# Encoder step with convolution, recurrence and gated delta-rule branches

A Trainium2 kernel in Tile, and a series of changes to it. Each change is traced through the code, then its result is given.

The kernel keeps the token matrix on chip as a high part `xh` and a low part `xl` and runs `Job` objects, each of which multiplies it, or another `rhs`, by one block of 128 weight columns. In `run` a `Job` accumulates three products over eight k tiles in PSUM for each of three chunks of 352 tokens and hands every chunk to its `evict` function. Between product groups `bg()` advances generators in `Queue` objects, which emit the short convolutions, the long convolution and the delta-rule work in between the matmuls. Tiles share slots by tag, for instance six for `ev`, and recorded accesses to a tile order its readers and writers across engines. Later phases multiply pairs of weight blocks with seven half-size products (`Pair`) and combine the branches through DRAM scratch.

## The inputs

The reference program's inputs, by name, type and shape:

~~~text
x_prompt: float32 [1, 1024, 1024]
x_sample: float32 [1, 32, 1024]
state_conv_a: float32 [1, 1, 2, 1024]
state_conv_b: float32 [1, 1, 3, 1024]
state_lru: float32 [1, 1, 1024]
state_conv_c: float32 [1, 1, 30, 1024]
state_conv_d: float32 [1, 1, 3, 3072]
state_delta: float32 [1, 1, 8, 128, 128]
ln_in_g: float32 [1024]
ln_in_b: float32 [1024]
w_in: float32 [1, 1024, 17424]
b_gate: float32 [1, 4, 1024]
a_conv_w: float32 [1, 3, 1024]
b_conv_w: float32 [1, 4, 1024]
b_conv_b: float32 [1, 1024]
b_wx: float32 [1, 8, 128, 128]
b_bx: float32 [1, 8, 128]
b_wa: float32 [1, 8, 128, 128]
b_ba: float32 [1, 8, 128]
b_lambda: float32 [1, 1024]
c_conv_w: float32 [1, 31, 1024]
c_conv_b: float32 [1, 1024]
c_ln_g: float32 [1, 1024]
c_ln_b: float32 [1, 1024]
d_conv_w: float32 [1, 4, 3072]
d_a_log: float32 [1, 8]
d_dt_bias: float32 [1, 8]
d_norm_g: float32 [1, 128]
w_branch: float32 [1, 4, 1024, 1024]
w_out: float32 [1, 1024, 1024]
ln_g: float32 [1, 1024]
ln_b: float32 [1, 1024]
~~~

## The kernel

This version passes the check below. Parts that the changes do not touch are left out, as marked.

~~~python
from contextlib import ExitStack
import numpy as np
import concourse.bass as bass
import concourse.tile as tile
from concourse import mybir
from concourse._compat import with_exitstack
F32 = mybir.dt.float32
F32R = mybir.dt.float32r
AF = mybir.ActivationFunctionType
OP = mybir.AluOpType
PSUM = bass.MemoryType.PSUM
DRAM = bass.MemoryType.DRAM
D = 1024
KT = 8
TP = 1024
TS = 32
T = TP + TS
NCH = 3
CW = 352
H = 8
ALPHA = 2.0 ** 0.25
LN_EPS = 1e-5
RMS_EPS = 1e-6
L2_EPS = 1e-6
OFF_A = 0
OFF_B = 4 * D
OFF_C = 6 * D
OFF_D = 9 * D
OFF_DZ = 12 * D
OFF_DA = 13 * D
OFF_G = OFF_DA + 16
M_A, M_B, M_C, M_D, M_DZ, M_G, M_AB = 0, 32, 48, 72, 96, 104, 136
NM = 137
_COLS = [("ln_in_g", 8, 1), ("ln_in_b", 8, 1), ("a_w", 8, 3), ("b_w", 8, 4), ("b_b", 8, 1), ("bx", 8, 1),
         ("ba", 8, 1), ("lam", 8, 1), ("c_w", 8, 31), ("c_b", 8, 1), ("c_g", 8, 1), ("c_bb", 8, 1),
         ("d_w", 24, 4), ("d_g", 1, 1), ("bg", 32, 1), ("lru", 8, 1), ("h_a", 8, 2), ("h_b", 8, 3), ("h_d", 24, 3)]
COL = {}
NCOL = 0
# ... lines 39 to 42 left out
def encoder_step(ctx: ExitStack, tc: tile.TileContext, I, O):
    nc = tc.nc
    act, dve, pool, pe, sp = nc.scalar, nc.vector, nc.gpsimd, nc.tensor, nc.sync
    const = ctx.enter_context(tc.tile_pool(name="const", bufs=1))
    wk = ctx.enter_context(tc.tile_pool(name="wk", bufs=2))
    wpool = ctx.enter_context(tc.tile_pool(name="wp", bufs=2))
    evp = ctx.enter_context(tc.tile_pool(name="evp", bufs=6, side="right"))
    xstack = ctx.enter_context(ExitStack())
    xpool = xstack.enter_context(tc.tile_pool(name="xp", bufs=1))
    banks = ctx.enter_context(ExitStack())
    PS = {}
    def psum(mm, aux_):
        banks.close()
        PS["mm"] = banks.enter_context(tc.tile_pool(name="mm", bufs=mm, space=PSUM))
        PS["aux"] = banks.enter_context(tc.tile_pool(name="aux", bufs=aux_, space=PSUM))
    psum(5, 3)
    def mmt():
        return PS["mm"].tile([128, 512], F32, name="mm")
    dram = ctx.enter_context(tc.tile_pool(name="scratch", bufs=1, space=DRAM))
    def aux(shape=(128, 4, 128)):
        return PS["aux"].tile(list(shape), F32, name="aux")
    cols = const.tile([128, NCOL], F32)
    ident = const.tile([128, 128], F32)
    rows = const.tile([128, 2, 8], F32)
    def bcast(src, n, m):
        return bass.AP(tensor=src.tensor, offset=src.offset, ap=[[0, 128], [m, n], [1, m]])
    def col(name, t, i=0):
        c0, k = COL[name]
        j = c0 + t * k + i
        return cols[:, j:j + 1]
    def colr(name, t):
        c0, k = COL[name]
        return cols[:, c0 + t * k:c0 + (t + 1) * k]
    st_a = const.tile([128, 2, 8, 2], F32)
    st_b = const.tile([128, 2, 8, 3], F32)
    st_d = const.tile([128, 2, 24, 3], F32)
    st_c = const.tile([128, 9, 8, 6], F32)
    st_l = const.tile([128, 2, 8], F32)
    xh = xpool.tile([128, KT, T], F32R)
    xl = xpool.tile([128, KT, T], F32R)
    d_x = dram.tile([9, 128, D], F32)
    d_gc = dram.tile([72, 128], F32)
    d_ab = dram.tile([128, 4096], F32)
    d_x2 = dram.tile([64, 4096], F32)
    d_yt = dram.tile([128, 4096], F32)
    d_abs = dram.tile([8, 1024], F32)
    d_yts = dram.tile([8, 1024], F32)
    d_a = dram.tile([18, 64, 4, 64], F32)
    d_t = [dram.tile([8, 128, T], F32, name=f"d_t{n}") for n in range(4)]
    d_z = [dram.tile([8, 128, T], F32, name=f"d_z{n}") for n in range(4)]
    d_gate = dram.tile([32, 128, T], F32)
    d_cp = dram.tile([8, 128, 1116], F32)
    d_bx = dram.tile([8, 128, T], F32)
    d_g = {n: dram.tile([18, 128, 4, 128], F32, name=f"d_{n}") for n in ("k", "qd", "ke", "r", "pt")}
    d_mr = dram.tile([18, 128], F32)
    d_mix = dram.tile([8, 128, T], F32)
    def tok(t):
        return (128 if t < 8 else TS), slice(t * 128, t * 128 + (128 if t < 8 else TS))
    def ev():
        return evp.tile([128, T], F32, name="ev")
    def cs(c):
        return slice(c[0], c[0] + c[1])
    chunks = [(i * CW, CW) for i in range(NCH)]
    early_chunks = [(0, 256), (256, 256), (512, 256), (768, 288)]
    queues = {}
    PARTS = 3
    class Queue:
        def __init__(self, rate, phase):
            self.rate, self.phase, self.acc, self.items = rate / PARTS, phase, phase, []
        def step(self):
            if not self.items:
                self.acc = self.phase
                return
            self.acc += self.rate
            while self.acc >= 0.999 and self.items:
                self.acc -= 1.0
                if next(self.items[0], self) is self:
                    self.items.pop(0)
        def drain(self):
            while self.items:
                for _ in self.items.pop(0):
                    pass
    def queue(name, rate, phase=0.0):
        queues[name] = Queue(rate, phase)
        return queues[name]
    def bg():
        for q in queues.values():
            q.step()
    def wsplit(src, p=None):
        p = p or wpool
        raw = wpool.tile([128, KT, 128], F32, name="wr")
        sp.dma_start(raw, src)
        hi = p.tile([128, KT, 128], F32R, name="wh", bufs=2 if p is wpool else 3)
        act.copy(hi, raw)
        lo = p.tile([128, KT, 128], F32R, name="wl", bufs=2 if p is wpool else 3)
        dve.tensor_sub(lo, raw, hi.bitcast(F32))
        return hi, lo
    def wsplit_ab(src, p=None):
        raw = wpool.tile([128, KT, 128], F32, name="wr")
        sp.dma_start(raw, src)
        hi = wpool.tile([128, KT, 128], F32R, name="wh")
        act.copy(hi, raw)
        dve.tensor_sub(hi[:, :, 16:32], raw[:, :, 0:16], hi[:, :, 0:16].bitcast(F32))
        return hi, None
    class Job:
        def __init__(self, src, evict, done=None, rhs=None, split=wsplit, before=None, kouter=False):
            self.src, self.evict, self.done, self.rhs, self.split = src, evict, done, rhs or XR, split
            self.before, self.kouter, self.w, self.bg = before, kouter, None, False
        def load(self, p=None):
            if self.w is None:
                self.w = self.split(self.src, p)
        def products(self):
            hi, lo = self.w
            if lo is None:
                return ((hi, 0), (hi, 1))
            return ((hi, 0), (hi, 1), (lo, 0))
        def chunk(self, c):
            ps = mmt()
            todo = [(w, self.rhs[r], k) for w, r in self.products() for k in range(KT)]
            for n, (w, r, k) in enumerate(todo):
                pe.matmul(ps[:, :c[1]], lhsT=w[:, k, :], rhs=r(k)[:, cs(c)], start=(n == 0), stop=(n == len(todo) - 1))
                if n % KT == KT - 1 and n < len(todo) - 1 and self.bg:
                    bg()
            self.evict(c, ps[:, :c[1]])
            if self.bg:
                bg()
        def all_chunks(self):
            pss = [mmt() for _ in range(NCH)]
            todo = [(w, self.rhs[r], k) for k in range(KT) for w, r in self.products()]
            for n, (w, r, k) in enumerate(todo):
                for ps, c in zip(pss, chunks):
                    pe.matmul(ps[:, :c[1]], lhsT=w[:, k, :], rhs=r(k)[:, cs(c)], start=(n == 0), stop=(n == len(todo) - 1))
            for ps, c in zip(pss, chunks):
                self.evict(c, ps[:, :c[1]])
    XR = (lambda k: xh[:, k, :], lambda k: xl[:, k, :])
    def run(jobs, after=None):
        for i, j in enumerate(jobs):
            j.load()
            nxt = jobs[i + 1] if i + 1 < len(jobs) else after
            if nxt is not None:
                nxt.load()
            if j.before:
                j.before()
            if j.kouter:
                j.all_chunks()
            else:
                j.bg = True
                for c in chunks:
                    j.chunk(c)
            if j.done:
                j.done()
    def layer_stats(small, xt, r):
        st = small.tile([128, 2, 6], F32, name="bnst")
        for i in range(2):
            dve.bn_stats(st[r, i], xt[r, i * 512:(i + 1) * 512])
        mv = small.tile([128, 2], F32, name="mv")
        dve.bn_aggr(mv[r], st[r])
        rs = small.tile([128, 1], F32, name="rs")
# ... lines 201 to 203 left out
        v = small.tile([128, 2], F32, name="nw")
# ... lines 205 to 209 left out
    def pieces(c):
        return ((0, c[1], 0),) if sum(c) < T else ((0, c[1] - TS, 0), (c[1] - TS, TS, 1))
    def pad_tile(K1, hist, p, name):
        t = p.tile([128, 1116 if K1 == 30 else 1062], F32, name=name, bufs=2)
        pool.memset(t[:, 0:K1], 0.0)
        if K1 == 30:
            sp.dma_start(t[:, K1 + 1024:2 * K1 + 1024], hist)
        else:
            pool.tensor_copy(t[:, K1 + 1024:2 * K1 + 1024], hist)
        return t
    def pad_at(t, K1, c, o, n, late):
        a = c[0] + o + K1 * (1 + late)
        return t[:, a:a + n]
    def new_state(dst, i, t, K1):
        pool.tensor_copy(dst[:, 0, i, :], t[:, 1024:1024 + K1])
        pool.tensor_copy(dst[:, 1, i, :], t[:, 1056 + K1:1056 + 2 * K1])
    def conv(pad, K, name, ci, out, bias, acc):
        K1 = K - 1
        W = 1056 + K1
        acc = acc[:, 0:W]
        act.activation(acc, pad[:, 0:W], AF.Identity, scale=col(name, ci, 0), bias=bias)
        for i in range(1, K1):
            yield
            dve.scalar_tensor_tensor(acc, pad[:, i:i + W], col(name, ci, i), acc, op0=OP.mult, op1=OP.add)
        yield
        for a, o, n in ((0, 0, 1024), (K1 + 1024, 1024, 32)):
            dve.scalar_tensor_tensor(out[:, o:o + n], pad[:, a + K1:a + K1 + n], col(name, ci, K1), acc[:, a:a + n], op0=OP.mult, op1=OP.add)
    def short(pad, K, name, ci, out, then):
        acc = p1.tile([128, 1062], F32, name="acc", bufs=1)
        yield from conv(pad, K, name, ci, out, 0.0, acc)
        then()
    def short_conv(pad, K, name, ci, out, bias=0.0, p=None, accn="accc"):
        acc = (p or wk).tile([128, 1062], F32, name=accn, bufs=1)
        for _ in conv(pad, K, name, ci, out, bias, acc):
            pass
    p1c = ctx.enter_context(ExitStack())
    p1 = p1c.enter_context(tc.tile_pool(name="p1", bufs=2))
    sm = p1c.enter_context(tc.tile_pool(name="sm", bufs=1))
    tri = sm.tile([128, 2, 128], F32)
    upper, ones = tri[:, 0], tri[:, 1]
    def softplus(out, x, shape):
        t, s, z = (sm.tile(shape, F32, name=n) for n in ("sp_t", "sp_s", "sp_z"))
# ... lines 252 to 264 left out
    def ab_job():
        def evict(c, ps):
            if c[0] == 0:
                abT[0] = ev()
            act.copy(abT[0][:32, cs(c)], ps[0:32])
        return Job(I["w_in"][M_AB], evict, decays, split=wsplit_ab)
    ab = sm.tile([128, 9, 16], F32)
    beta, ga, gc, eks, egc, kss, qss, cb, c1, c2, eq = (
        sm.tile([128, 9, 8], F32, name=n) for n in ("beta", "ga", "gc", "eks", "egc", "kss", "qss", "cb", "c1", "c2", "eq"))
    gend = sm.tile([128, 9, 8], F32)
    def decays():
# ... lines 276 to 289 left out
        nea = sm.tile([128, 9, 8], F32, name="sp_s")[:, 0]
# ... lines 291 to 314 left out
    qkv_t = {}
    def qkv_job(j, h, early=False):
        i = j * 8 + h
        s = {}
        def evict(c, ps):
            if c[0] == 0:
                s["p"] = pad_tile(3, colr("h_d", i), wk if early else p1, "padc" if early else "pad")
            for o, n, late in pieces(c):
                act.copy(pad_at(s["p"], 3, c, o, n, late), ps[:, o:o + n])
        def done():
            new_state(st_d, i, s["p"], 3)
            o = ev()
            def then():
                qkv_t[j, h] = o
                if j == 2:
                    for i in (1, 0, 2):
                        act.activation(qkv_t[i, h], qkv_t[i, h], AF.Silu)
                    qa.items.append(gdn_a(h))
            qt.items.append(short(s["p"], 4, "d_w", i, o, then))
        return Job(I["w_in"][M_D + i], evict, done)
    def bc(a, n=128):
        return a[:, :, None].to_broadcast([a.shape[0], a.shape[1], n])
    def gt(name, bufs=1):
        return POOL[-1].tile([128, 4, 128], F32, name=name, bufs=bufs)
    POOL = []
    stage = ExitStack()
    def next_stage(name):
        stage.close()
        POOL.append(stage.enter_context(tc.tile_pool(name=name, bufs=1)))
    def gdn_a(h):
        hg, h4 = divmod(h, 4)
        kT, qT, vT = (qkv_t.pop((j, h)) for j in (1, 0, 2))
        for _ in range(3 if h == 0 else 0):
            yield
        groups = [(0, 4, 128), (4, 4, 128), (8, 1, TS)]
        kqh, kql = (POOL[-1].tile([128, 8, 2, 128], F32R, name=n) for n in ("kqh", "kql"))
        for i, t in enumerate((kT, qT)):
            v = t[:, 0:TP].rearrange("p (c n) -> p c n", c=8)
            act.copy(kqh[:, :, i], v)
            dve.tensor_sub(kql[:, :, i], v, kqh[:, :, i].bitcast(F32))
            yield
        def put(name, t, c0, n, L, p=128):
            dst = d_g[name][hg * 9 + c0:hg * 9 + c0 + n, :p, h4, :L]
            sp.dma_start(dst.rearrange("c p n -> p c n"), t)
        def tv(t, c0, n, L):
            return t[:, c0 * 128:c0 * 128 + n * L].rearrange("p (c n) -> p c n", c=n)
        for c0, n, L in groups:
            put("k", tv(kT, c0, n, L), c0, n, L)
            cr = slice(c0, c0 + n)
            junk = gp.tile([128, 128], mybir.dt.bfloat16, name="junk")
            for src, dst in ((kT, kss), (qT, qss)):
                ps = aux()
                for c in range(n):
                    pe.transpose(ps[:L, c, :], tv(src, c0, n, L)[:, c, :], ident)
                for c in range(n):
                    act.activation(junk[:L], ps[:L, c, :], AF.Square, accum_out=dst[:L, c0 + c, h:h + 1])
                if src is kT:
                    ke = gt("st", 2)
                    dve.tensor_mul(ke[:L, :n], ps[:L, :n], bc(eks[:L, cr, h]))
                    put("ke", ke[:L, :n], c0, n, 128, L)
                yield
        r2 = gp.tile([128, 9], F32, name="r2")
# ... lines 377 to 379 left out
        dve.scalar_tensor_tensor(c2[:, :, h], cb[:, :, h], -1.0, egc[:, :, h], op0=OP.mult, op1=OP.mult)
        act.activation(r2, r2, AF.Sqrt)
        dve.tensor_mul(c1[:, :, h], r2, beta[:, :, h])
        for c0, n, L in groups:
            cr = slice(c0, c0 + n)
            Gb = gt("Gb")
            src = d_gc[c0 * 8 + h:c0 * 8 + h + 1, 0:L]
            sp.dma_start(Gb[:, :n, :L], bass.AP(tensor=src.tensor, offset=src.offset, ap=[[0, 128], [8 * 128, n], [1, L]]))
            E = gt("E", 1)
            for c in range(n):
                dve.tensor_scalar(E[:L, c, :L], Gb[:L, c, :L], gc[:L, c0 + c, h:h + 1], None, op0=OP.subtract)
            act.activation(E[:L, :n, :L], E[:L, :n, :L], AF.Abs)
            act.activation(E[:L, :n, :L], E[:L, :n, :L], AF.Exp, scale=-1.0)
            EU = gt("EU")
            pool.affine_select(EU[:L, :n, :L], E[:L, :n, :L], pattern=[[0, n], [1, L]], compare_op=OP.is_ge, fill=0.0, base=0, channel_multiplier=-1)
            act.activation(Gb[:, :n, :L], Gb[:, :n, :L], AF.Exp)
            dve.tensor_mul(Gb[:, :n, :L], Gb[:, :n, :L], tv(qT, c0, n, L))
            put("qd", Gb[:, :n, :L], c0, n, L)
            ps = aux()
            for c in range(n):
                pe.transpose(ps[:L, c, :], tv(vT, c0, n, L)[:, c, :], ident)
            R = gt("st", 2)
            dve.tensor_mul(R[:L, :n], ps[:L, :n], bc(c1[:L, cr, h]))
            put("r", R[:L, :n], c0, n, 128, L)
            yield
            A = gt("st", 2)
            PT = gt("st", 2)
            def decayed(ps, step, c, m):
                for i in range(m):
                    dve.scalar_tensor_tensor(A[:L, c + i, :L], ps[:L, i * step, :L], cb[:L, c0 + c + i, h:h + 1], E[:L, c + i, :L], op0=OP.mult, op1=OP.mult)
                dve.tensor_mul(PT[:L, c:c + m, :L], ps[:L, 1:4:step, :L][:, :m], EU[:L, c:c + m, :L])
# ... lines 411 to 435 left out
    def eliminate(a, x, tmp, N):
        P = a.shape[0]
# ... lines 438 to 450 left out
    def base():
        a = POOL[-1].tile([128, 64, 64], F32, name="ba")
        x = POOL[-1].tile([128, 64, 64], F32, name="bx")
        tmp = POOL[-1].tile([128, 1024], F32, name="bt")
# ... lines 455 to 468 left out
    def base_s():
        a = POOL[-1].tile([128, 32, 32], F32, name="sa")[:8]
        x = POOL[-1].tile([128, 32, 32], F32, name="sx")[:8]
        tmp = POOL[-1].tile([128, 256], F32, name="st")[:8]
        sp.dma_start(a, d_abs.rearrange("p (i j) -> p i j", i=32))
        yield from eliminate(a, x, tmp, 32)
        dve.tensor_copy(a, x.rearrange("p i j -> p j i"))
        sp.dma_start(d_yts.rearrange("p (i j) -> p i j", i=32), a)
        qi.items.append(inverses_s())
        qs.items.append(states(0, [8]))
        qs.items.append(states(1, [8]))
    XY = []
    nxy = [0]
    inv_t = {}
    def next_xy():
        nxy[0] += 1
        return XY[nxy[0] % 2]
    def load_g(name, hg, c, bufs, p=128, L=128):
        t = gt("l_" + name, bufs)
        sp.dma_start(t[:p, :, :L], d_g[name][hg * 9 + c, :p, :, :L])
        return t
    def inverses(hg):
        for c in range(8):
            while len(inv_t) >= 2:
                yield
            X, Y = next_xy()
# ... lines 495 to 499 left out
            A = POOL[-1].tile([128, 4, 64], F32, name="l_a")
# ... lines 501 to 506 left out
            Q = POOL[-1].tile([128, 4, 64], F32, name="Q")
# ... lines 508 to 515 left out
    def inverses_s():
        for hg in range(2):
            while len(inv_t) >= 2:
                yield
            _, Y = next_xy()
            src = d_yts.rearrange("h (i j) -> i h j", h=8, i=32)
            sp.dma_start(Y[:TS, :, :TS], src[:, hg * 4:hg * 4 + 4])
            inv_t[hg, 8] = Y
            yield
    def states(hg, chunks):
        S = None
        if hg == 0 and chunks[0] == 0:
            dve.tensor_scalar(eq, qss, L2_EPS, 128.0 * RMS_EPS, op0=OP.add, op1=OP.mult)
        for c in chunks:
            L, ts = tok(c)
            kT = load_g("k", hg, c, 1, 128, L)
            qd = load_g("qd", hg, c, 1, 128, L)
            ke = load_g("ke", hg, c, 1, L, 128)
            R = load_g("r", hg, c, 1, L, 128)
            PT = load_g("pt", hg, c, 1, L, L)
            hs = slice(hg * 4, hg * 4 + 4)
            if c == 8:
                S = gt("S", 2)
                sp.dma_start(S, I["delta"][hs].rearrange("h p n -> p h n"))
                yield
            if S is not None:
                ps = aux()
                for h in range(4):
                    pe.matmul(ps[:L, h, :], lhsT=kT[:, h, :L], rhs=S[:, h, :], start=True, stop=True)
                for h in range(4):
                    dve.scalar_tensor_tensor(R[:L, h], ps[:L, h], c2[:L, c, hg * 4 + h:hg * 4 + h + 1], R[:L, h], op0=OP.mult, op1=OP.add)
                yield
            while (hg, c) not in inv_t:
                yield
            Y = inv_t[hg, c]
            ps = aux()
            for h in range(4):
                pe.matmul(ps[:L, h, :], lhsT=Y[:L, h, :L], rhs=R[:L, h, :], start=True, stop=True)
            U = gt("U")
            act.copy(U[:L], ps[:L])
            del inv_t[hg, c]
            yield
            ps = aux()
            for h in range(4):
                pe.matmul(ps[:, h, :], lhsT=ke[:L, h, :], rhs=U[:L, h, :], start=True, stop=True)
            S2 = gt("S", 2)
            if S is not None:
                for h in range(4):
                    dve.scalar_tensor_tensor(S2[:, h], S[:, h], gend[:, c, hg * 4 + h:hg * 4 + h + 1], ps[:, h], op0=OP.mult, op1=OP.add)
            else:
                act.copy(S2, ps)
            if c >= 7:
                sp.dma_start(O["p_delta" if c == 7 else "s_delta"][hs].rearrange("h p n -> p h n"), S2)
            ps = aux()
            for h in range(4):
                if S is not None:
                    pe.matmul(ps[:L, h, :], lhsT=qd[:, h, :L], rhs=S[:, h, :], start=True, stop=False)
                pe.matmul(ps[:L, h, :], lhsT=PT[:L, h, :L], rhs=U[:L, h, :], start=S is None, stop=True)
            S = S2
            o = gt("o")
            f = gp.tile([128, 3, 4], F32, name="f")
            act.copy(o[:L], ps[:L])
            junk = gp.tile([128, 128], mybir.dt.bfloat16, name="junk")
            for h in range(4):
# ... lines 580 to 586 left out
            ps = aux()
            for h in range(4):
                pe.transpose(ps[:, h, :L], o[:L, h, :], ident[:L, :L])
            oT = gt("oT")
            act.activation(oT[:, :, :L], ps[:, :, :L], AF.Copy, scale=col("d_g", 0))
            sp.dma_start(d_t[3][hs, :, ts].rearrange("h p n -> p h n"), oT[:, :, :L])
    def c_jobs(i, later=False):
        s = {}
        def sig(c, ps):
            if c[0] == 0:
                s["s"] = ev()
            act.activation(s["s"][:, cs(c)], ps, AF.Sigmoid)
        def glu(c, ps):
            if c[0] == 0:
                while len(qc.items) > 1:
                    if next(qc.items[0], qc) is qc:
                        qc.items.pop(0)
                s["p"] = pad_tile(30, I["hist_c"][i], wk, "padc")
            for o, n, late in pieces(c):
                dve.tensor_mul(pad_at(s["p"], 30, c, o, n, late), ps[:, o:o + n], s["s"][:, c[0] + o:c[0] + o + n])
        def done():
            p = s["p"]
            sp.dma_start(O["p_conv_c"][i], p[:, 1024:1054])
            sp.dma_start(O["s_conv_c"][i], p[:, 1086:1116])
            if later:
                sp.dma_start(d_cp[i], p)
            else:
                qc.items.append(c_conv(i, p))
        return [Job(I["w_in"][M_C + 8 + i], sig), Job(I["w_in"][M_C + i], glu, done)]
    def c_conv(i, pad=None):
        if pad is None:
            pad = wk.tile([128, 1116], F32, name="padc", bufs=2)
# ... lines 619 to 622 left out
        acc = wk.tile([128, 1086], F32, name="accc", bufs=1)
# ... lines 624 to 628 left out
        for t0, n in ((0, 4), (4, 4), (8, 1)):
            yield
            L = tok(t0)[0]
# ... lines 632 to 636 left out
    def stats_c():
        mv = wk.tile([128, 9, 2], F32, name="mvc", bufs=1)
        pool.memset(mv, 0.0)
        for t in range(9):
            L = tok(t)[0]
# ... lines 642 to 644 left out
        rs, w = (wk.tile([128, 9], F32, name=n, bufs=1) for n in ("rsc", "nwc"))
        act.activation(rs, mv[:, :, 1], AF.Sqrt)
        mr = wk.tile([128, 2, 9], F32, name="mrc", bufs=1)
# ... lines 648 to 660 left out
    def a_jobs(i, late=False):
        s = {}
        def xa(c, ps):
            if c[0] == 0:
                s["x"] = ev()
            act.copy(s["x"][:, cs(c)], ps)
        def cx(c, ps):
            if c[0] == 0:
                s["p"] = pad_tile(2, colr("h_a", i), wk if late else p1, "padc" if late else "pad")
            for o, n, lt in pieces(c):
                dve.tensor_mul(pad_at(s["p"], 2, c, o, n, lt), ps[:, o:o + n], s["x"][:, c[0] + o:c[0] + o + n])
        def cx_done():
            new_state(st_a, i, s["p"], 2)
            s["y"] = ev()
            if late:
                short_conv(s["p"], 3, "a_w", i, s["y"])
            else:
                qt.items.append(short(s["p"], 3, "a_w", i, s["y"], lambda: s.update(ready=True)))
        def xs(c, ps):
            while not (late or "ready" in s):
                if next(qt.items[0], qt) is qt:
                    qt.items.pop(0)
            dve.tensor_mul(s["y"][:, cs(c)], ps, s["y"][:, cs(c)])
        def xs_done():
            sp.dma_start(d_t[0][i], s["y"])
        return [Job(I["w_in"][M_A + 16 + i], xa), Job(I["w_in"][M_A + 8 + i], cx, cx_done), Job(I["w_in"][M_A + i], xs, xs_done)]
    qi = queue("inv", 1.9)
    qs = queue("state", 1.9, 0.67)
    qa = queue("gdn_a", 3)
    qu = queue("base", 1.7)
    qt = queue("short", 2)
    qc = queue("conv", 1.45)
    ORDER = "A0 A1 X0 C0 X1 A2 C1 X2 A3 C2 X3 A4 C3 X4 A5 C4 X5 C5 C6 C7"
    N_CONV = 4
    first = [ab_job(), qkv_job(1, 0), qkv_job(0, 0), qkv_job(2, 0, True), qkv_job(1, 1, True)]
    with tc.tile_pool(name="p0", bufs=2) as p0:
        X0 = {}
        def load_x(t):
            X0[t] = p0.tile([128, D], F32, name="xt", bufs=4)
            sp.dma_start(X0[t][:tok(t)[0]], I["x_prompt"][tok(t)[1], :] if t < 8 else I["x_sample"])
        def norm_x(t):
            L, ts = tok(t)
            if t + 2 < 9:
                load_x(t + 2)
            xt = X0[t]
            mu, rs = layer_stats(p0, xt, slice(0, L))
            dve.tensor_scalar(xt[:L], xt[:L], mu, rs, op0=OP.subtract, op1=OP.mult)
        def turn_x(t):
            L, ts = tok(t)
            xt = X0[t]
            for hf in range(2):
                ps = aux()
# ... lines 713 to 715 left out
                z = p0.tile([128, 4, 128], F32, name="z", bufs=4)
# ... lines 717 to 754 left out
        for j in first:
            j.done()
            if j is first[1]:
                qt.drain()
        qt.rate = 3 / PARTS
    gp = p1c.enter_context(tc.tile_pool(name="gp", bufs=1))
    for b in range(2):
        XY.append((gp.tile([128, 4, 64], F32, name=f"x{b}"), gp.tile([128, 4, 128], F32, name=f"y{b}")))
        pool.memset(XY[b][1], 0.0)
    p1c.enter_context(stage)
    next_stage("ga")
    jobs = []
    for h in range(1, 8):
        jobs += [qkv_job(j, h) for j in (1, 0, 2) if (j, h) != (1, 1)]
    def slower():
        qt.rate = 2 / PARTS
    jobs[4].before = slower
    a_rest = {}
    for n in ORDER.split():
        i = int(n[1])
        if n[0] == "A":
            a = a_jobs(i)
            jobs += a[:2]
            a_rest[i] = a[2:]
        else:
            jobs += a_rest[i] if n[0] == "X" else c_jobs(i, i >= N_CONV)
    last = a_jobs(6, True) + a_jobs(7, True)
    run(jobs, last[0])
    for q in (qa, qu, qi, qs):
        while q.items:
            bg()
    nsp = const.tile([128, 2, 8], F32)
    nlam = sm.tile([128, 8], F32)
    c0 = COL["lam"][0]
    dve.tensor_scalar(nlam, cols[:, c0:c0 + 8], -1.0, None, op0=OP.mult)
    softplus(nsp[:, 0], nlam, [128, 8])
    dve.tensor_scalar(nsp[:, 1], nsp[:, 0], -8.0, None, op0=OP.mult)
    dve.tensor_scalar(nsp[:, 0], nsp[:, 0], -4.0, None, op0=OP.mult)
    qt.drain()
    qc.drain()
    p1c.close()
    HT = T // 2
    HC = HT // 2
    w2c = xstack.enter_context(ExitStack())
    w2 = w2c.enter_context(tc.tile_pool(name="w2", bufs=1))
    TH = {j: w2.tile([128, 4, HT], F32R, name=f"th{j}") for j in (1, 2, 4)}
    TL = {j: w2.tile([128, 4, HT], F32R, name=f"tl{j}") for j in (1, 2, 4)}
    lo_t, up_t = slice(0, HT), slice(HT, T)
    def build_t():
        f = lambda a: a.bitcast(F32)
        late = []
        for k in range(4):
            h11, h12, h21, h22 = (f(xh[:, j, t]) for j, t in ((k, lo_t), (k, up_t), (4 + k, lo_t), (4 + k, up_t)))
            l11, l12, l21, l22 = (f(xl[:, j, t]) for j, t in ((k, lo_t), (k, up_t), (4 + k, lo_t), (4 + k, up_t)))
            def split(t, th, tl):
                act.copy(th, t)
                dve.tensor_sub(tl, t, f(th))
# ... lines 812 to 838 left out
    XS = {"11": lambda p, k: (xh, xl)[p][:, k, lo_t], "21": lambda p, k: (xh, xl)[p][:, 4 + k, lo_t],
# ... lines 840 to 842 left out
    class Pair:
        def __init__(self, sp_, sq_, func, bias, out):
            self.src, self.func, self.bias, self.out, self.ops = (sp_, sq_), func, bias, out, {}
        def load(self):
            self.raw = [wpool.tile([128, KT, 128], F32, name="wr") for _ in range(2)]
            for t, s in zip(self.raw, self.src):
                sp.dma_start(t, s)
        def prep(self):
            P, Q = self.raw
            a11, a12, a21, a22 = P[:, 0:4], P[:, 4:8], Q[:, 0:4], Q[:, 4:8]
            def split(name, src, p, tag):
                t = p.tile([128, KT, 128], F32R, name=tag)
                act.copy(t[:, 0:4], src)
                dve.tensor_sub(t[:, 4:8], src, t[:, 0:4].bitcast(F32))
                self.ops[name] = t
            s = w2.tile([128, 4, 128], F32, name="s")
            dve.tensor_add(s, a21, a22)
            split("11", a11, wpool, "wh")
            yield
            split("t1", s, wpool, "wh")
            dve.tensor_sub(s, s, a11)
            yield
            split("t2", s, wpool, "wl")
            split("21", a12, wpool, "wl")
            yield
            dve.tensor_sub(a12, a12, s)
            dve.tensor_sub(a21, a11, a21)
            split("t3", a21, w2, "o3")
            yield
            split("t4", a22, w2, "o4")
            yield
            split("22", a12, w2, "o2")
        def run(self, step):
            res = [ev(), ev()]
            ps, mu = {}, {}
            def product(j, name, bank, start, then, stop=False):
                if start:
                    ps[bank] = [mmt(), mmt()]
                w = self.ops[name]
                for c in range(2):
                    b = ps[bank][c][:, :HC]
                    sl = slice(c * HC, (c + 1) * HC)
                    n = 0
                    for k in range(4):
                        for wo, p in ((0, 0), (0, 1), (4, 0)):
                            pe.matmul(b, lhsT=w[:, wo + k, :], rhs=XS[name](p, k)[:, sl], start=(start and n == 0), stop=(stop and n == 11), skip_group_check=True)
                            n += 1
                    then(c, b)
                    if c == 0:
                        bg()
                step(j)
                bg()
            def keep(name):
                def then(c, b):
                    if c == 0:
                        mu[name] = w2.tile([128, HT], F32, name="mu", bufs=2)
                    act.copy(mu[name][:, c * HC:(c + 1) * HC], b)
                return then
            def plus(i, half, name):
                def then(c, b):
                    a = half * HT + c * HC
                    dve.tensor_add(res[i][:, a:a + HC], b, mu[name][:, c * HC:(c + 1) * HC])
                    if c == 1:
                        half_done(i, half)
                return then
            def half_done(i, half):
                t = res[i][:, half * HT:(half + 1) * HT]
                if self.func is not None:
                    act.activation(t, t, self.func, bias=self.bias[i])
                self.out(i, half, t)
            def m7(c, b):
                keep("u2")(c, b)
                plus(1, 1, "u2")(c, ps["c"][c][:, :HC])
            def m4(c, b):
                act.activation(res[1][:, c * HC:(c + 1) * HC], b, self.func or AF.Copy, bias=self.bias[1] if self.func else 0.0)
                if c == 1:
                    self.out(1, 0, res[1][:, lo_t])
            product(1, "11", "a", True, keep("m1"))
            product(2, "t1", "c", True, lambda c, b: None)
            product(3, "t2", "a", False, keep("u1"))
            product(4, "21", "b", True, plus(0, 0, "m1"), True)
            product(5, "t3", "a", False, m7)
            product(6, "t4", "a", False, m4, True)
            product(7, "22", "c", False, plus(0, 1, "u1"), True)
    def run_pairs(pairs, after):
        pairs[0].load()
        for _ in pairs[0].prep():
            pass
        split3 = T3.pop
        for n, p in enumerate(pairs):
            nxt = pairs[n + 1] if n + 1 < len(pairs) else None
            nx = pairs[n + 2] if n + 2 < len(pairs) else None
            if n == 0:
                if nxt:
                    nxt.load()
                for t, th, tl in T3:
                    act.copy(th, t)
                    dve.tensor_sub(tl, t, th.bitcast(F32))
            st = {"now": p.rest if n else None, "nxt": nxt.prep() if nxt else None}
            def step(j):
                if j == 1:
                    if st["now"] is not None:
                        for _ in st["now"]:
                            pass
                    if n and nxt:
                        nxt.load()
                elif j >= 3 and nxt:
                    next(st["nxt"], None)
                elif j >= 6 and after is not None and nxt is None:
                    after.load()
            p.run(step)
            if nxt:
                nxt.rest = st["nxt"]
    def b_mix(i):
# ... lines 957 to 959 left out
        wr = wk.tile([128, 2, 128], F32, name="gwr", bufs=1)
        wh = wk.tile([128, 2, 128], F32R, name="gwh", bufs=1)
        wl = wk.tile([128, 2, 128], F32R, name="gwl", bufs=1)
# ... lines 963 to 968 left out
        acc = wk.tile([128, 1062], F32, name="accc", bufs=1)
# ... lines 970 to 973 left out
        xhi, xlo = (evp.tile([128, T], F32R, name="ev") for _ in range(2))
# ... lines 975 to 977 left out
        g = wk.tile([128, T], F32, name="padc", bufs=2)
        gx = wk.tile([128, T], F32, name="accc", bufs=1)
        for c in chunks:
            for t, j, b in ((g, 1, "ba"), (gx, 0, "bx")):
                ps = PS["aux"].tile([128, 512], F32, name="aux")
# ... lines 983 to 1013 left out
    def pair_of(src, dst, func=None, bias=None, then=None):
        def out(i, half, t):
            sp.dma_start(dst[i][:, half * HT:(half + 1) * HT], t)
            if then and half == 1 and i == 0:
                then()
        return Pair(I["w_in"][src], I["w_in"][src + 1], func, bias or [0.0, 0.0], out)
    def started(i):
        def then():
            qm.items.append(b_mix(i))
            qm.items.append(b_mix(i + 1))
        return then
# ... lines 1025 to 1034 left out
    Y_H, Y_L = [None] * 8, [None] * 8
    YR = (lambda k: Y_H[k], lambda k: Y_L[k])
    G = {}
    def wb_job(n, d, prev, last):
        s = {}
        def before():
            G[d] = ev() if not last or d < 6 else (g2.tile([128, T], F32, name="g2") if d == 6 else wk.tile([128, T], F32, name="accc", bufs=1))
            sp.dma_start(G[d], d_gate[n * 8 + d])
            if prev:
                s["m"] = wk.tile([128, T], F32, name="padc", bufs=2)
                sp.dma_start(s["m"], d_mix[d])
        def evict(c, ps):
            dve.tensor_mul(G[d][:, cs(c)], ps, G[d][:, cs(c)])
            if prev:
                dve.tensor_add(G[d][:, cs(c)], G[d][:, cs(c)], s["m"][:, cs(c)])
        def done():
            if not last:
                sp.dma_start(d_mix[d], G[d])
# ... lines 1053 to 1057 left out
    yp = ctx.enter_context(tc.tile_pool(name="yp", bufs=1))
    g2 = yp
    def put_y(i, y):
        Y_H[i] = yp.tile([128, T], F32R, name=f"yh{i}")
        Y_L[i] = yp.tile([128, T], F32R, name=f"yl{i}")
        act.copy(Y_H[i], y)
        dve.tensor_sub(Y_L[i], y, Y_H[i].bitcast(F32))
    def st(dtype=F32, n=T):
        return yp.tile([128, n], dtype, name="st", tag="st", bufs=16)
# ... lines 1067 to 1088 left out
    def w_out():
        for k in range(KT):
            w = wk.tile([128, T], F32, name="padc", bufs=2)
            sp.dma_start(w[:, :D], I["w_out"][k * 128:(k + 1) * 128, :])
            yield
            woh.append(st(F32R, D))
            wol.append(st(F32R, D))
            act.copy(woh[k], w[:, :D])
            dve.tensor_sub(wol[k], w[:, :D], woh[k].bitcast(F32))
            yield
# ... lines 1099 to 1119 left out
    gi, bi = (wpool.tile([128, D], F32, name="wh") for _ in range(2))
    go, bo = (wpool.tile([128, D], F32, name="wl") for _ in range(2))
# ... lines 1122 to 1124 left out
    for t in (8, 0, 1, 2, 3, 4, 5, 6, 7):
        r = slice(0, 128) if t < 8 else slice(96, 128)
        ts = slice(t * 128, t * 128 + 128) if t < 8 else slice(928, 1056)
        xr = wk.tile([128, T], F32, name="padc", bufs=2)[r, :D]
# ... lines 1129 to 1147 left out
def _tiles(w):
    n = w.shape[1] // 128
    return np.ascontiguousarray(w.reshape(KT, 128, n, 128).transpose(2, 1, 0, 3))
def _cols(w):
    k, n = w.shape
    return w.reshape(k, n // 128, 128).transpose(2, 1, 0).reshape(128, -1)
def kernel(**inputs):
# ... lines 1155 to 1186 left out
    I = {k: nc.dram_tensor(f"in_{k}", v.shape, F32, kind="ExternalInput").ap() for k, v in arrays.items()}
    O = {k: nc.dram_tensor(f"out_{k}", s, F32, kind="ExternalOutput").ap() for k, s in outs.items()}
# ... lines 1189 to 1191 left out
    g = {k: r[f"out_{k}"] for k in outs}
    def state(x, n, k):
        return np.ascontiguousarray(x.reshape(128, n, k).transpose(2, 1, 0).reshape(1, 1, k, n * 128))
    res = [g["y_prompt"][None], g["y_sample"][None]]
# ... lines 1196 to 1201 left out
~~~

## The check

Each version is built for the chip and then run in the instruction-level simulator with its race detector on. The run must end, and the outputs must be finite and agree with the reference within bounds. A version can fail by a data race (a PSUM bank conflict among them), a semaphore race, a deadlock, NaN or inf, wrong values, a read of memory that it has not written, or a refusal by the build. The simulator fills memory that was never written with NaN and refuses most reads of bytes that still belong to an earlier tile. Tile gives a tile its slot at its first write; tiles of one tag take their slots in the order in which the code first writes them, while other ready work may be reordered; a deadlock over slots is found when the kernel is built.

## Change 1, to the kernel above

~~~diff
--- before.py
+++ after.py
@@ -175,6 +175,22 @@
             for ps, c in zip(pss, chunks):
                 self.evict(c, ps[:, :c[1]])
     XR = (lambda k: xh[:, k, :], lambda k: xl[:, k, :])
+    def together(jobs, after):
+        for j in jobs:
+            j.load()
+            j.before()
+        pss = [[mmt() for _ in range(NCH)] for _ in jobs]
+        for k in range(KT):
+            for j, b in zip(jobs, pss):
+                for i, (w, r) in enumerate(j.products()):
+                    for ps, c in zip(b, chunks):
+                        pe.matmul(ps[:, :c[1]], lhsT=w[:, k, :], rhs=j.rhs[r](k)[:, cs(c)], start=(k == i == 0), stop=(k == KT - 1 and i == 2))
+        for j, b in zip(jobs, pss):
+            if j is jobs[-1]:
+                after.load()
+            for ps, c in zip(b, chunks):
+                j.evict(c, ps[:, :c[1]])
+            j.done()
     def run(jobs, after=None):
         for i, j in enumerate(jobs):
             j.load()
@@ -344,7 +360,7 @@
     def gdn_a(h):
         hg, h4 = divmod(h, 4)
         kT, qT, vT = (qkv_t.pop((j, h)) for j in (1, 0, 2))
-        for _ in range(3 if h == 0 else 0):
+        for _ in range(3):
             yield
         groups = [(0, 4, 128), (4, 4, 128), (8, 1, TS)]
         kqh, kql = (POOL[-1].tile([128, 8, 2, 128], F32R, name=n) for n in ("kqh", "kql"))
@@ -380,12 +396,13 @@
         dve.scalar_tensor_tensor(c2[:, :, h], cb[:, :, h], -1.0, egc[:, :, h], op0=OP.mult, op1=OP.mult)
         act.activation(r2, r2, AF.Sqrt)
         dve.tensor_mul(c1[:, :, h], r2, beta[:, :, h])
-        for c0, n, L in groups:
-            cr = slice(c0, c0 + n)
-            Gb = gt("Gb")
+        def load_decay(c0, n, L):
+            Gb = gt("Gb", 2)
             src = d_gc[c0 * 8 + h:c0 * 8 + h + 1, 0:L]
             sp.dma_start(Gb[:, :n, :L], bass.AP(tensor=src.tensor, offset=src.offset, ap=[[0, 128], [8 * 128, n], [1, L]]))
-            E = gt("E", 1)
+            return Gb
+        def decay(Gb, c0, n, L):
+            E, EU = gt("E", 2), gt("EU", 2)
             for c in range(n):
                 dve.tensor_scalar(E[:L, c, :L], Gb[:L, c, :L], gc[:L, c0 + c, h:h + 1], None, op0=OP.subtract)
             act.activation(E[:L, :n, :L], E[:L, :n, :L], AF.Abs)
@@ -535,7 +552,7 @@
             PT = load_g("pt", hg, c, 1, L, L)
             hs = slice(hg * 4, hg * 4 + 4)
             if c == 8:
-                S = gt("S", 2)
+                S = gt(f"S{hg}", 2)
                 sp.dma_start(S, I["delta"][hs].rearrange("h p n -> p h n"))
                 yield
             if S is not None:
@@ -551,14 +568,14 @@
             ps = aux()
             for h in range(4):
                 pe.matmul(ps[:L, h, :], lhsT=Y[:L, h, :L], rhs=R[:L, h, :], start=True, stop=True)
-            U = gt("U")
+            U = gt(f"U{hg}")
             act.copy(U[:L], ps[:L])
             del inv_t[hg, c]
             yield
             ps = aux()
             for h in range(4):
                 pe.matmul(ps[:, h, :], lhsT=ke[:L, h, :], rhs=U[:L, h, :], start=True, stop=True)
-            S2 = gt("S", 2)
+            S2 = gt(f"S{hg}", 2)
             if S is not None:
                 for h in range(4):
                     dve.scalar_tensor_tensor(S2[:, h], S[:, h], gend[:, c, hg * 4 + h:hg * 4 + h + 1], ps[:, h], op0=OP.mult, op1=OP.add)
@@ -871,6 +888,9 @@
             yield
             split("t4", a22, w2, "o4")
             yield
+            split("21", a12, w2, "o3")
+            yield
+            dve.tensor_sub(a12, a12, s)
             split("22", a12, w2, "o2")
         def run(self, step):
             res = [ev(), ev()]
@@ -895,7 +915,7 @@
             def keep(name):
                 def then(c, b):
                     if c == 0:
-                        mu[name] = w2.tile([128, HT], F32, name="mu", bufs=2)
+                        mu[name] = w2.tile([128, HT], F32, name="mu", bufs=3)
                     act.copy(mu[name][:, c * HC:(c + 1) * HC], b)
                 return then
             def plus(i, half, name):
@@ -920,9 +940,9 @@
             product(1, "11", "a", True, keep("m1"))
             product(2, "t1", "c", True, lambda c, b: None)
             product(3, "t2", "a", False, keep("u1"))
-            product(4, "21", "b", True, plus(0, 0, "m1"), True)
-            product(5, "t3", "a", False, m7)
-            product(6, "t4", "a", False, m4, True)
+            product(4, "t3", "a", False, m7)
+            product(5, "t4", "a", False, m4, True)
+            product(6, "21", "b", True, plus(0, 0, "m1"), True)
             product(7, "22", "c", False, plus(0, 1, "u1"), True)
     def run_pairs(pairs, after):
         pairs[0].load()
~~~

The change adds a `together` helper, splits the decay part of `gdn_a` into `load_decay` and `decay`, gives `S` and `U` one tag per `hg`, and reorders the products of `Pair`. Two things are to be checked: whether `gdn_a` writes the `qd`, `r` and `pt` blocks of `d_g` for every group, and whether `prep` puts `a12` less a single `s` into operand `"22"`.

Before the change the body under `for c0, n, L in groups:` runs three times per head. It holds `put("qd", ...)`, `put("r", ...)` and the tiles `A` and `PT`. The diff puts `def load_decay(c0, n, L):` and `def decay(Gb, c0, n, L):` in place of the loop header, so the old body becomes the body of `decay`. Both names are new, every added line is printed, and none calls either.

The body therefore runs zero times: no `qd`, `r` or `pt` block is written, and `decayed` fills no `A`. `d_ab`, 128 rows of 4096, is the scratch for `base`, whose `ba` tile is `[128, 64, 64]`, as `d_abs` is for `base_s`. With no `A` to fill it, it is still all NaN when `base` needs it.

`prep` holds a second fault. It keeps the first `dve.tensor_sub(a12, a12, s)` and gains another, so `"22"` receives `a12` less twice `s`. `Pair` works in `w2`, opened after `p1c.close()`, so the NaN of `d_ab` is met first.

Verdict: it produces NaN or inf.

Result: the version produced NaN or inf.

~~~text
NonfiniteError: d_ab_90 has 524288 nan elements, 100%
~~~

## Change 2, to the kernel above

~~~diff
--- before.py
+++ after.py
@@ -684,8 +684,8 @@
         def xs_done():
             sp.dma_start(d_t[0][i], s["y"])
         return [Job(I["w_in"][M_A + 16 + i], xa), Job(I["w_in"][M_A + 8 + i], cx, cx_done), Job(I["w_in"][M_A + i], xs, xs_done)]
-    qi = queue("inv", 1.9)
-    qs = queue("state", 1.9, 0.67)
+    qi = queue("inv", 1.2)
+    qs = queue("state", 1.2, 0.67)
     qa = queue("gdn_a", 3)
     qu = queue("base", 1.7)
     qt = queue("short", 2)
~~~

The change lowers the rate of the queues `qi` and `qs` from 1.9 to 1.2, so that their generators advance less often per `bg()` call. Two things are to be checked: whether `states` has consumed an entry of `inv_t` before `next_xy` hands out its buffers again, and whether the loop over `(qa, qu, qi, qs)` after `run` finishes every remaining generator before `p1c.close()`.

`next_xy()` is reached only past `while len(inv_t) >= 2:`, and `qi` advances only `items[0]`, so at most one entry waits when a buffer pair is handed out. Producer and consumer both count chunks upward, and for chunk 8 both take `hg` 0 before 1, so that entry is the newest. `nxy[0] % 2` alternates two pairs, so the pair handed out is the other one. Its earlier reads, the matmuls with `lhsT=Y[:L, h, :L]`, are emitted before `del inv_t[hg, c]`, and the recorded accesses make the next write of that tile wait for them. The rate enters none of these conditions.

1.2 over `PARTS` is 0.4, so five `bg()` calls give two advances, and more work is left after `run`. `while q.items:` has no trip limit, and each `bg()` steps all queues. While `qi` waits for room in `inv_t`, `qs` moves and deletes entries; while `qs` waits for a key, `qi` makes it. `base_s` fills both before `qu` is empty, ahead of their turn. All four lists are empty before `p1c.close()`.

Verdict: it passes the check.

Result: the version passed the check.

## Change 3, to the kernel above

~~~diff
--- before.py
+++ after.py
@@ -675,11 +675,8 @@
             if late:
                 short_conv(s["p"], 3, "a_w", i, s["y"])
             else:
-                qt.items.append(short(s["p"], 3, "a_w", i, s["y"], lambda: s.update(ready=True)))
+                qt.items.append(short(s["p"], 3, "a_w", i, s["y"], lambda: None))
         def xs(c, ps):
-            while not (late or "ready" in s):
-                if next(qt.items[0], qt) is qt:
-                    qt.items.pop(0)
             dve.tensor_mul(s["y"][:, cs(c)], ps, s["y"][:, cs(c)])
         def xs_done():
             sp.dma_start(d_t[0][i], s["y"])
~~~

The change removes the loop in `xs` that advances `qt` until `ready` is set, and makes the `then` callback of that `short` a no-op. Two things are to be checked: whether `short` has written all of `s["y"]` before the first `tensor_mul` of `xs`, and whether the `bg()` steps between `cx_done` and `xs` carry `qt` past all older items for every `i`.

With K = 3, `short` needs three advances: the activation, the step with i = 1, and the last pair, which writes columns 0 to 1023 and 1024 to 1055, all of `s["y"]`. A job makes nine `bg()` calls. After `slower` each call adds 2/3 to `qt.acc`, so three advances take five calls from zero. Between `cx_done` and `xs` lie the two jobs of A1 for i = 0 (18 calls), X0 and C0 for i = 1 (27), and the two jobs of one C entry for i = 2 to 5 (18). The last pair is emitted well ahead of the `tensor_mul`, and the recorded accesses order the two.

The three items that `first` leaves need 12 advances. At one per call, `jobs[0]` takes nine and `jobs[1]` the rest together with the newly added four. Later a qkv `short` needs four advances, six calls, and each job has nine, so it ends within the next job. The last one ends in the `xa` job of A0. `qt` is thus empty at each `cx_done`.

Verdict: it passes the check.

Result: the version passed the check.

## Change 4, on top of change 2

~~~diff
--- before.py
+++ after.py
@@ -690,7 +690,7 @@
     qu = queue("base", 1.7)
     qt = queue("short", 2)
     qc = queue("conv", 1.45)
-    ORDER = "A0 A1 X0 C0 X1 A2 C1 X2 A3 C2 X3 A4 C3 X4 A5 C4 X5 C5 C6 C7"
+    ORDER = "A0 A1 C0 A2 C1 A3 C2 A4 C3 A5 C4 C5 C6 C7"
     N_CONV = 4
     first = [ab_job(), qkv_job(1, 0), qkv_job(0, 0), qkv_job(2, 0, True), qkv_job(1, 1, True)]
     with tc.tile_pool(name="p0", bufs=2) as p0:
@@ -769,15 +769,9 @@
     def slower():
         qt.rate = 2 / PARTS
     jobs[4].before = slower
-    a_rest = {}
     for n in ORDER.split():
         i = int(n[1])
-        if n[0] == "A":
-            a = a_jobs(i)
-            jobs += a[:2]
-            a_rest[i] = a[2:]
-        else:
-            jobs += a_rest[i] if n[0] == "X" else c_jobs(i, i >= N_CONV)
+        jobs += a_jobs(i) if n[0] == "A" else c_jobs(i, i >= N_CONV)
     last = a_jobs(6, True) + a_jobs(7, True)
     run(jobs, last[0])
     for q in (qa, qu, qi, qs):
~~~

The change drops the X entries from `ORDER` and `a_rest` from the loop, so that all three jobs of `a_jobs(i)` run in succession. Two things are to be checked: whether the loop in `xs` advances `qt` until `short` has written all of `s["y"]`, and whether the six slots of `ev` come free in the order in which the new sequence first writes its tiles.

`cx_done` appends `short` to `qt`, and the `xs` job now follows at once. Its chunk 0 makes two `bg()` calls before `evict`, which at 2/3 each give one advance of the three that K = 3 needs. The loop in `xs` then calls `next(qt.items[0], qt)` twice: the first emits the step with i = 1, the second emits the pair that writes columns 0 to 1055 and runs `then()`, which sets `ready`. That call returns `qt`, so the item is popped and the loop ends before the first `tensor_mul`.

In `ev`, `s["x"]` lives from `xa` to the last chunk of `cx`, `s["y"]` from the end of `short` inside `xs` to the DMA of `xs_done`, and the tile of `sig` up to `glu`. Run in succession, these hold one slot at a time. The version it starts from has the same first two jobs and then holds two, `y` of A0 beside `x` of A1. Every job still makes nine calls that advance `qa`, so the tiles of `gdn_a` are read at the same pace beside fewer others. Each first write waits only for readers emitted earlier.

Verdict: it passes the check.

Result: the version passed the check.

## Change 5, to the kernel above

~~~diff
--- before.py
+++ after.py
@@ -690,7 +690,7 @@
     qu = queue("base", 1.7)
     qt = queue("short", 2)
     qc = queue("conv", 1.45)
-    ORDER = "A0 A1 X0 C0 X1 A2 C1 X2 A3 C2 X3 A4 C3 X4 A5 C4 X5 C5 C6 C7"
+    ORDER = "A0 A1 C0 A2 C1 A3 C2 A4 C3 A5 C4 C5 C6 C7"
     N_CONV = 4
     first = [ab_job(), qkv_job(1, 0), qkv_job(0, 0), qkv_job(2, 0, True), qkv_job(1, 1, True)]
     with tc.tile_pool(name="p0", bufs=2) as p0:
~~~

The change removes the X entries from `ORDER` and leaves the loop that builds `jobs` as it is. Two things are to be checked: whether the `xs` job of every `i` from 0 to 5 reaches `jobs` so that `d_t[0][i]` is written, and whether the six slots of `ev` come free in the order in which the new sequence first writes its tiles.

The loop stores `a_rest[i] = a[2:]` at each A entry and adds only `a[:2]`, the `xa` and `cx` jobs, to `jobs`. The third job, with `xs` and `xs_done`, is added solely by `jobs += a_rest[i] if n[0] == "X"`. The new `ORDER` has six A entries, eight C entries and no X entry, so that branch is never taken, and six lists of one job stay in `a_rest`. `xs_done` holds `sp.dma_start(d_t[0][i], s["y"])`. It runs only for the jobs in `last`, i = 6 and 7. Slices 0 to 5 of `d_t[0]`, each 128 by 1056, are never filled, and this scratch is what carries the first branch to the output phase. Memory that was never written is NaN in the simulator, so the first such slice taken up is NaN throughout.

The `ev` slots are not what stops it. `s["x"]` ends with `cx`, the tile of `sig` ends with `glu`, and `s["y"]`, written by the last step of `short`, gets no reader and is released after that write. The build finds slots for all of them.

Verdict: it produces NaN or inf.

Result: the version produced NaN or inf.

~~~text
NonfiniteError: d_t0_96 has 135168 nan elements, 100%
~~~

## Change 6, on top of change 4

~~~diff
--- before.py
+++ after.py
@@ -675,11 +675,8 @@
             if late:
                 short_conv(s["p"], 3, "a_w", i, s["y"])
             else:
-                qt.items.append(short(s["p"], 3, "a_w", i, s["y"], lambda: s.update(ready=True)))
+                qt.items.append(short(s["p"], 3, "a_w", i, s["y"], lambda: None))
         def xs(c, ps):
-            while not (late or "ready" in s):
-                if next(qt.items[0], qt) is qt:
-                    qt.items.pop(0)
             dve.tensor_mul(s["y"][:, cs(c)], ps, s["y"][:, cs(c)])
         def xs_done():
             sp.dma_start(d_t[0][i], s["y"])
@@ -690,7 +687,7 @@
     qu = queue("base", 1.7)
     qt = queue("short", 2)
     qc = queue("conv", 1.45)
-    ORDER = "A0 A1 C0 A2 C1 A3 C2 A4 C3 A5 C4 C5 C6 C7"
+    ORDER = "A0 A1 X0 C0 X1 A2 C1 X2 A3 C2 X3 A4 C3 X4 A5 C4 X5 C5 C6 C7"
     N_CONV = 4
     first = [ab_job(), qkv_job(1, 0), qkv_job(0, 0), qkv_job(2, 0, True), qkv_job(1, 1, True)]
     with tc.tile_pool(name="p0", bufs=2) as p0:
~~~

The change removes the loop in `xs` that advances `qt` until `ready` is set, and puts the X entries back into `ORDER`. Two things are to be checked: whether `short` has written all of `s["y"]` before the first `tensor_mul` of `xs`, and whether the loop over `ORDER` adds the `xs` job at each X entry and `c_jobs(i)` once for each `i`.

In the version it starts from, the loop over `ORDER` adds all of `a_jobs(i)` at an A entry, and this diff leaves it so. The `xs` job of A0 therefore comes right after `cx_done`, which appends a `short` of three advances to an empty `qt`. Before the chunk 0 `evict` there are two `bg()` calls. At 2/3 each, `acc` goes to 0.67 and 1.33: one advance, only the activation into `acc`. With the waiting loop gone, `dve.tensor_mul(s["y"][:, cs(c)], ps, s["y"][:, cs(c)])` is then emitted first. It reads columns 0 to 351 of an `ev` tile that nothing has written, in a slot whose bytes belong to an earlier `ev` tile, and the read is refused. On a chip the third advance, within chunk 1, would also overwrite that product, so the values would be wrong.

The second place fails too. An X entry takes the `else` arm, so X0 to X5 add `c_jobs(i)` a second time for i = 0 to 5, twelve extra jobs. The first of them follows A1, so the read in A0 is met first.

Verdict: it reads memory that it has not written, or goes out of bounds.

Result: the version read memory that it had not written, or went out of bounds.

~~~text
RuntimeError: Attempt to read data for sbuf tensor ev_4782 (id: 465) accessed memory that's potentially conflicting with
  - ev_3629 (line 102, id: 360)
~~~
